# A change to a kernel

A Trainium2 kernel in raw Bass. Each change is traced through the code before it is run; then its result is given, and at the end why.

## The inputs

From the reference program:

~~~python
D_MODEL = 1024
BATCH = 1
SEQ = 1024
DEPTH = 1
DEC_BATCH = 8
DEC_SEQ = 8
PAST_LEN = 8192
PAGE_SIZE = 128
N_BRANCH = 4
W_BR = D_MODEL // 2
POOL_WINDOWS = (2, 4, 8, 16)
N_POOL_GROUPS = 4
POOL_GW = W_BR // N_POOL_GROUPS
POOL_PREV = max(POOL_WINDOWS) - 1
SCONV_K = 3
CCONV_K = 31
CHUNK = 128
N_SGU_GROUPS = 4
SGU_GW = W_BR // N_SGU_GROUPS
N_MEM = 256
N_XHEADS = 4
XHEAD_DIM = D_MODEL // N_XHEADS
D_FF = 4 * D_MODEL
EPS = 1e-6
SPLIT_POINTS = (W_BR, 2 * W_BR, 3 * W_BR, 4 * W_BR, 6 * W_BR, 8 * W_BR)
PROJ_W = 8 * W_BR + N_BRANCH * D_MODEL
kernel_name = 'gated_parallel_pool_conv_sgu_conformer_decoder_step'
~~~

The reference program's inputs, by name, type and shape:

~~~text
x_prompt: float32 [1, 1024, 1024]
x_sample: float32 [8, 8, 1024]
state_pool: float32 [1, 8, 15, 512]
state_sconv: float32 [1, 8, 2, 512]
state_cconv: float32 [1, 8, 30, 512]
cache_mem_k: float32 [1, 8, 256, 4, 256]
cache_mem_v: float32 [1, 8, 256, 4, 256]
mem_prompt: float32 [1, 256, 1024]
norm_mix_g: float32 [1, 1024]
w_in: float32 [1, 1024, 8192]
pool_w: float32 [1, 4, 128, 128]
pool_scale: float32 [1, 512]
sconv_w: float32 [1, 3, 512]
sgu_ln_g: float32 [1, 512]
sgu_ln_b: float32 [1, 512]
sgu_w: float32 [1, 4, 128, 128]
sgu_b: float32 [1, 4, 128]
cconv_w: float32 [1, 31, 512]
cconv_b: float32 [1, 512]
cconv_ln_g: float32 [1, 512]
cconv_ln_b: float32 [1, 512]
w_branch: float32 [1, 4, 512, 1024]
b_gate: float32 [1, 4, 1024]
w_mix_out: float32 [1, 1024, 1024]
norm_x_g: float32 [1, 1024]
norm_mem_g: float32 [1, 1024]
w_xq: float32 [1, 1024, 1024]
w_xk: float32 [1, 1024, 1024]
w_xv: float32 [1, 1024, 1024]
w_xo: float32 [1, 1024, 1024]
norm_ffn_g: float32 [1, 1024]
w_ff1: float32 [1, 1024, 4096]
w_ff2: float32 [1, 4096, 1024]
norm_f_g: float32 [1024]
~~~

## The kernel

This version passes the check below. Parts that the changes do not touch are left out, as marked.

~~~python
from contextlib import ExitStack
import concourse.bass as bass
from concourse import mybir
F32 = mybir.dt.float32
F32R = mybir.dt.float32r
ALU = mybir.AluOpType
ACT = mybir.ActivationFunctionType
AX_X = mybir.AxisListType.X
P = 128
D_MODEL = 1024
SEQ = 1024
DEC_B, DEC_L = 8, 8
N_SAMPLE = DEC_B * DEC_L
T = SEQ + N_SAMPLE
W_BR = 512
KT = D_MODEL // P
CT = W_BR // P
N_MEM = 256
MT = N_MEM // P
HEADS = 4
# ... lines 21 to 24 left out
SCONV_K, CCONV_K = 3, 31
TOK_TILES = [(i * P, min(P, T - i * P)) for i in range(9)]
# ... lines 27 to 38 left out
PHASE1 = ([("D", 0), ("D", 1)] + [("CV", g) for g in range(4)] +
# ... lines 40 to 42 left out
S_CU = len(PHASE1)
S_A = S_CU + 12
S_B = S_A + 4
S_GATE = S_B + 12
S_MIX = S_GATE + 48
S_Q = S_MIX + 8
S_XO = S_Q + 8
# ... lines 50 to 70 left out
AUX = {name: n for n, name in enumerate(AUX_ORDER)}
RING_XT, RING_C, RING_A, RING_B, RING_D = 0, 9, 13, 17, 21
RING_OF = {2: RING_C, 0: RING_A, 1: RING_B, 3: RING_D}
Y_PARTS = [(0, 5 * P), (5 * P, 6 * P), (6 * P, 8 * P)]
# ... lines 75 to 82 stand in the diff
    def link(self, ins):
        self.n += 1
        ins.then_inc(self.sem, 1)
        self.eng.wait_ge(self.sem, self.n)
# ... lines 87 to 90 left out
def _build(nc, a, o, scratch, ctx):
# ... lines 92 to 94 left out
    def S(name):
        return ctx.enter_context(nc.semaphore(name))
# ... lines 97 to 101 left out
    w_raw = at("w_raw", [P, 2, 1024], o_w)
    w_hi = at("w_hi", [P, 2, 1024], o_w + 8192, F32R)
    w_lo = at("w_lo", [P, 2, 1024], o_w + 16384, F32R)
# ... lines 105 to 138 left out
    v_tok = at("v_tok", [P, 9, W_BR], oV)
# ... lines 140 to 155 left out
    ln_g = at("ln_g", [P, W_BR], o_t)
    ln_b = at("ln_b", [P, W_BR], o_t + 2048)
# ... lines 158 to 161 left out
    bn_mv = small[:, 72:90].rearrange("p (t s) -> p t s", t=9)
    v_rstd = small[:, 91:100]
# ... lines 164 to 214 left out
    ready = [S("acc0_ready"), S("acc1_ready")]
    drained = [S("acc0_drained"), S("acc1_drained")]
# ... lines 217 to 222 stand in the diff
    setup_in, maps_in, vec_in, bd_in, ws_masked = (S("setup_in"), S("maps_in"), S("vec_in"), S("bd_in"),
                                                    S("ws_masked"))
# ... lines 225 to 230 left out
    v_var, v_std, v_norm = S("v_var"), S("v_std"), S("v_norm")
# ... lines 232 to 275 left out
    def hsplit(t):
        if t < 9:
            t0, tw = TOK_TILES[t]
# ... lines 279 to 294 left out
    block = ctx.enter_context(nc.Block())
    @block.sync
# ... lines 297 to 303 stand in the diff
            if n >= 4:
                m = n - 4
                if m < 11:
                    sp.wait_ge(xn_ready, m + 1)
                else:
                    sp.wait_ge(aux_ready, AUX[f"x{m - 11}"] + 1)
            sp.dma_start(xring[0:x_height(t), n % 4, :], x_rows(t)).then_inc(x_in[n % 4], 16)
        for n in range(4):
            load_x(n, n)
        def load(dst, src, sem=setup_in):
            sp.dma_start(dst, src, allow_slow_non_contiguous=True).then_inc(sem, 16)
        def first_slab(z):
            kind, j = PHASE1[z]
# ... lines 317 to 340 left out
        for ct in range(CT):
            slab(S_CU + 3 * ct, w_in[:, :, (IN_CU + ct) * P:(IN_CU + ct + 1) * P])
            for j in range(2):
                g, q = ct // 2, 2 * (ct % 2) + j
                slab(S_CU + 3 * ct + 1 + j, w_sq["w_xv"][:, 2 * q:2 * q + 2, W_BR * g:W_BR * g + W_BR], kts=2)
        for ct in range(CT):
            slab(S_A + ct, w_in[:, :, (IN_A + ct) * P:(IN_A + ct + 1) * P])
        for ct in range(CT):
            for j, col in enumerate((IN_BH, IN_BC, IN_BB)):
                slab(S_B + 3 * ct + j, w_in[:, :, (col + ct) * P:(col + ct + 1) * P])
        def gate_slabs(q, k, i=None, step=0):
            for j, (what, mm) in enumerate((("g", 0), ("g", 1), ("p", 0), ("g", 2), ("g", 3), ("p", 2))):
                z = S_GATE + 12 * q + 6 * step + j
                col = (4 * step + mm) * P + ((IN_G + 8 * k) * P if what == "g" else 0)
                if i is not None:
                    col = sp.snap(i * 4 * P + col)
                if what == "g":
# ... lines 358 to 363 stand in the diff
                    gate_slabs(q, k, step=step)
            else:
                with sp.Fori(0, 2) as i:
                    gate_slabs(q, k, i)
        def square(z0, w, m0, m1):
            with sp.Fori(0, (m1 - m0) // 2) as i:
                for j in range(2):
                    col = sp.snap(i * 2 * P + (m0 + j) * P)
# ... lines 372 to 374 left out
        sp.wait_ge(ready[n % 2], n // 2 + 1)
# ... lines 376 to 388 left out
        sp.wait_ge(kv_stored, 8 * 16)
        for n in range(4):
            if n < 3:
                sp.wait_ge(xs_used, n + 1)
            else:
                sp.wait_ge(ready[(N_Q + 7) % 2], (N_Q + 7) // 2 + 1)
            kv_load(n)
        square(S_XO, w_sq["w_xo"], 0, 2)
        for n in (5, 4, *range(6, 18)):
            if n == 4:
                sp.wait_ge(pv_ready, 16)
            elif n == 5:
                sp.wait_ge(at_vl, 1)
            elif n < 14:
                sp.wait_ge(ks_t, n - 5)
            else:
                sp.wait_ge(so_ready, n - 13)
# ... lines 406 to 413 left out
        sp.wait_ge(ready[n % 2], n // 2 + 1)
        sp.dma_start(gf[:, :], a["norm_f_g"].unsqueeze(0).broadcast_to([P, D_MODEL])).then_inc(gf_in, 16)
        square(S_FF + 56, w_ff2[3], 2, 8)
        for t, (t0, tw) in enumerate(TOK_TILES):
            sp.wait_ge(y_ready, t + 1)
            dst = o["y_prompt"][0][t0:t0 + tw, :] if t < 8 else o["y_sample"].rearrange("b l d -> (b l) d")
            sp.dma_start(dst, y_tok[0:tw, t, :]).then_inc(y_out[t % 4], 16)
        for j in range(4):
            sp.wait_ge(y_out[j], 16 * len(range(j, 9, 4)))
    @block.gpsimd
    def _(pool):
# ... lines 425 to 429 left out
        chain.link(nc.gpsimd.memset(bd_raw[:, :, :], 0.0))
# ... lines 431 to 435 left out
        def split(z, i=None):
            pool.wait_ge(w_in_dram[z % 2], 16 * (z // 2 + 1) if i is None else i * 16 + 16 * (z // 2 + 1))
            if i is not None:
                pool.wait_ge(w_begun, i * 2 + z)
            for half in range(2):
# ... lines 441 to 447 stand in the diff
        split(0)
        pool.wait_ge(bd_in, 16 * DEC_B)
        pool.wait_ge(setup_in, SETUP)
        nc.gpsimd.affine_select(out=ws_raw[:, :, :], in_=ws_raw[:, :, :], compare_op=ALU.is_ge, fill=0.0, base=0,
                                pattern=[[0, HEADS], [-1, P]], channel_multiplier=1).then_inc(ws_masked, 1)
        nc.gpsimd.affine_select(out=bd_raw[:, :, :], in_=bd_raw[:, :, :], compare_op=ALU.is_ge, fill=0.0, base=0,
                                pattern=[[0, HEADS], [-1, N_SAMPLE]], channel_multiplier=1).then_inc(ws_masked, 1)
        for t in range(11):
            pool.wait_ge(hhi_done, t + 1)
            pool.wait_ge(*scaled_tile(t))
            hi, lo = hsplit(t)
            fb = fbuf[:, t % 2, 0:KT * x_height(t)].rearrange("p (k n) -> p k n", k=KT)
# ... lines 460 to 468 stand in the diff
                                ALU.mult).then_inc(at_vh, 1)
        pool.wait_ge(at_vh, 1)
        nc.gpsimd.tensor_tensor(flat(v_lo[:, :, :]), kvring[:, 1, :], flat(v_hi[:, :, :]).bitcast(F32),
                                ALU.subtract).then_inc(at_vl, 1)
# ... lines 473 to 478 left out
        with pool.Fori(0, (S_END - S_XO) // 2) as i:
            for j in range(2):
                split(S_XO + j, i)
    @block.tensor
    def _(pe):
        tr = nc.tensor.transpose
        mmul = nc.tensor.matmul
        def take(n, i=None, per=0):
            if i is None:
                if n >= 2:
                    pe.wait_ge(drained[n % 2], n // 2)
            else:
                pe.wait_ge(drained[n % 2], i * (per // 2) + n // 2)
# ... lines 492 to 494 left out
        def terms(slot, ofs, r_hi, r_lo):
# ... lines 496 to 503 stand in the diff
            acc = pset(n)
            first = wait_slab
            for kt in range(kts):
                if wait_slab and kt in (0, kts // 2):
                    wait_half(z, int(kt > 0), i, per_z)
                if arrive is not None:
                    pe.wait_ge(arrive[0], arrive[1] + kt + 1)
                o0 = kt * P if ofs is None else ofs(kt)
                for e, (w, r) in enumerate(terms(z % 2, o0, r_hi, r_lo)):
                    for c, (c0, cw) in enumerate(CHUNKS):
                        mm = mmul(acc[:, c, 0:cw], w, r[:, kt, c0:c0 + cw],
                                  start=(kt == 0 and e == 0), stop=(kt == kts - 1 and e == 2))
                        if first:
                            mm.then_inc(w_begun, 1)
# ... lines 518 to 532 left out
        def product_chunk(n, z, c, r_hi, r_lo, between=None, kts=range(KT), free=False):
# ... lines 534 to 536 left out
            for kt in kts:
                if c == 0 and kt in (0, KT // 2):
                    wait_half(z, int(kt > 0))
                for e, (w, r) in enumerate(terms(z % 2, kt * P, r_hi, r_lo)):
                    mm = mmul(pset(n)[:, c, 0:cw], w, r[:, kt, c0:c0 + cw],
                              start=(kt == 0 and e == 0), stop=(kt == KT - 1 and e == 2))
                    if c == 0 and kt == 0 and e == 0:
                        mm.then_inc(w_begun, 1)
# ... lines 545 to 547 left out
        def square_sum(name, n, count):
            take_aux(name)
            pe.wait_ge(sumsq, count)
# ... lines 551 to 557 left out
        def kv_group(name, z, quarter):
# ... lines 559 to 561 left out
            for kk in range(2):
                wait_half(z, kk)
                kt = 2 * quarter + kk
                for e, (m, w) in enumerate(((mem_hi, w_hi), (mem_lo, w_hi), (mem_hi, w_lo))):
                    for mt in range(MT):
# ... lines 567 to 569 left out
                        if kk == 0 and e == 0 and mt == 0:
                            mm.then_inc(w_begun, 1)
# ... lines 572 to 593 left out
        def tails(name, head, count):
            take_aux(name)
            pe.wait_ge(tails_ready, count)
# ... lines 597 to 632 left out
        def first_chunk(c, half=None):
# ... lines 634 to 667 left out
        for z, (kind, j) in enumerate(PHASE1):
# ... lines 669 to 698 left out
        for ct in range(CT):
# ... lines 700 to 842 left out
        product_chunk(N_XO, S_XO, 2, mv_hi, mv_lo).then_inc(ready[N_XO % 2], 1)
# ... lines 844 to 874 left out
        def last_rows(G):
            pe.wait_ge(last_added, G + 1)
            for t in Y_GROUPS[G]:
                t0, tw = TOK_TILES[t]
# ... lines 879 to 891 left out
    def _(act):
        chain = Chain(act, act_step)
        def copy(out, in_, **kw):
            return nc.scalar.activation(out, in_, ACT.Copy, **kw)
        def wait_ready(n, i=None, per=0):
            act.wait_ge(ready[n % 2], n // 2 + 1 if i is None else i * (per // 2) + n // 2 + 1)
        def drain(n, out, func=ACT.Copy, **kw):
            wait_ready(n)
            for s, d in zip(pspans(n), spans(out)):
                ins = nc.scalar.activation(d, s, func, **kw)
# ... lines 902 to 907 stand in the diff
        vectors = [(vec_raw[row:row + a[name].shape[1], :], a[name][0])
                   for name, row in (("cconv_w", VA_CCW), ("sconv_w", VA_SCW))]
# ... lines 910 to 924 left out
        def token_root(t):
            h = x_height(t)
            act.wait_ge(var_done, t + 1)
            nc.scalar.activation(ss[0:h, t:t + 1], ss[0:h, t:t + 1], ACT.Sqrt).then_inc(std_done, 1)
        def token_hi(t):
            act.wait_ge(*scaled_tile(t))
            hi, lo = hsplit(t)
            copy(hi, fbuf[:, t % 2, 0:KT * x_height(t)].rearrange("p (k n) -> p k n", k=KT)).then_inc(hhi_done, 1)
        act.wait_ge(zeros_ready, 1)
        for s_ in range(9 + 3):
# ... lines 935 to 943 left out
            if s_ == 2:
# ... lines 945 to 948 left out
                copy(vec_b[:, :].rearrange("p (r c) -> p r c", c=CT), tables[:, VA_N:nv, :]).then_inc(aux_drained, 1)
            if s_ == 6:
                act.wait_ge(aux_ready, AUX["ws"] + 1)
                copy(flat(ws_t[:, :, :]), PS[:, 2, :])
                copy(flat(bd_t[:, :, :]), PS[0:N_SAMPLE, 5, 0:HEADS * N_SAMPLE]).then_inc(aux_drained, 1)
            if s_ == 8:
                act.wait_ge(aux_ready, AUX["pl"] + 1)
                copy(flat(st_pool[:, :, :]), PS[:, 2, 0:CT * 120])
                copy(flat(st_sc[:, :, :]), PS[:, 5, 0:CT * 16]).then_inc(aux_drained, 1)
# ... lines 958 to 971 left out
        def x_out(t):
            act.wait_ge(aux_ready, AUX[f"x{t}"] + 1)
            ring_free(t)
            t0, tw = TOK_TILES[t]
            copy(oring[:, t % 2, 0:KT * tw], flat(PS[:, 6:8, :])[:, 0:KT * tw]).then_inc(aux_drained, 1)
            act.wait_ge(aux_drained, AUX[f"x{t}"] + 1)
            act.dma_start(xt_dram[:, :, t0:t0 + tw].rearrange("k p t -> p k t"),
                          oring[:, t % 2, 0:KT * tw].rearrange("p (k t) -> p k t", k=KT)).then_inc(outs[t % 2], 16)
        def v_rows(g):
# ... lines 981 to 984 left out
            copy(v_tok[0:N_SAMPLE, 8, g * P:(g + 1) * P], PS[0:N_SAMPLE, 6, 0:P]).then_inc(aux_drained, 1)
        def store_ring(k, dst, ready_sem, count):
            act.wait_ge(ready_sem, count)
            act.dma_start(dst, oring[:, k % 2, :]).then_inc(outs[k % 2], 16)
        def store_rows(aux_name, stage, head, new, out_prompt, out_sample):
            act.wait_ge(aux_ready, AUX[aux_name] + 1)
            copy(stage[:, 0, :], PS[0:N_SAMPLE, 6, :])
            copy(stage[0:head, 1, :], PS[0:head, 7, :]).then_inc(aux_drained, 1)
# ... lines 993 to 997 left out
        def kv_rows(which, g):
# ... lines 999 to 1003 left out
            copy(flat(kv_out[:, :, :]), flat(PS[:, 6:8, :])).then_inc(aux_drained, 1)
            act.wait_ge(aux_drained, AUX[name] + 1)
            out = o["mem_k_prompt" if which == 0 else "mem_v_prompt"][0, 0].rearrange("m h d -> m (h d)")
# ... lines 1007 to 1013 stand in the diff
                    act.wait_ge(drained[n % 2], n // 2 + 1)
# ... lines 1015 to 1017 left out
                drain(N_OF["D", j], tmp[2][:, :], ACT.Sigmoid)
                if j == 0:
# ... lines 1020 to 1028 stand in the diff
                    x_out(3)
                else:
                    v_rows(j - 1)
                    for t in {1: (4, 5), 2: (6,), 3: (7,)}[j]:
                        x_out(t)
                drain(N_OF["CV", j], vring[:, j % 2, :], ACT.Gelu_apprx_tanh)
# ... lines 1035 to 1045 stand in the diff
            if g >= 1:
# ... lines 1047 to 1052 stand in the diff
            n = N_A_IN[g]
            if g >= 2:
# ... lines 1055 to 1059 left out
            copy(eheads(e, POOL_H), st_pool[:, g, :].rearrange("p (b l) -> p b l", b=DEC_B))
            for s, d in zip(ppieces(n), epieces(e, POOL_H)):
# ... lines 1062 to 1067 stand in the diff
                extend(g + 1)
            else:
                drain(N_B_H[0], b_h[:, :])
            ring_free(RING_A + g)
# ... lines 1072 to 1077 stand in the diff
            if i is None:
                if u >= 1:
# ... lines 1080 to 1086 left out
        def stage_hi(u, i=None):
            q, ct = u // 4, u % 4
            if i is None:
                act.wait_ge(stage_in, 16 * (u + 1))
                copy(br_hi[q % 2][:, ct, :], stage_of(q)).then_inc(br_hi_done, 1)
            else:
                act.wait_ge(stage_in, i * 32 + 16 * (u + 1))
                copy(flat(br_hi[q % 2][:, bass.ds(i * 2 + ct, 1), :]), stage_of(q)).then_inc(br_hi_done, 1)
        for ct in range(CT):
# ... lines 1096 to 1108 stand in the diff
                    if c >= 2:
                        act.wait_ge(dn_acc, c - 1)
                    nc.scalar.activation(tmp[2 if c == 0 else 0][:, :], slots_d[:, c, 0:T],
                                         ACT.Square).then_inc(dn_sq, 1)
            if ct == 2:
                act.wait_ge(dn_var, 1)
                nc.scalar.activation(tmp[2][:, :], tmp[2][:, :], ACT.Sqrt).then_inc(dn_std, 1)
        store_ring(RING_B + 3, br_dram[1, 3], ring_full, CT)
        for ct in range(CT):
# ... lines 1118 to 1152 left out
        def residual_tiles(ph, n0):
            with act.Fori(0, 4) as i:
                for j in range(2):
# ... lines 1156 to 1161 left out
                    copy(flat(xs_hi[:, bass.ds(i * 2 + j, 1), :]), tmp[1][:, :]).then_inc(xs_hi_done, 1)
        def root(ph):
            act.wait_ge(r_var, ph + 1)
            nc.scalar.activation(tmp[0][:, :], tmp[0][:, :], ACT.Sqrt).then_inc(r_std, 1)
        residual_tiles(0, N_MIX)
        root(0)
        def query_hi(m, n, i=None):
            act.wait_ge(drained[n % 2], n // 2 + 1 if i is None else i + (n // 2 + 1))
            dst = mv_hi[:, m, :] if i is None else flat(mv_hi[:, bass.ds(i * 2 + m, 1), :])
            copy(dst, tmp[1 + m % 2][:, :]).then_inc(mv_hi_done, 1)
# ... lines 1172 to 1177 left out
        for g in range(4):
            act.wait_ge(at_t, g + 1)
            copy(flat(kt_hi[:, 2 * g:2 * g + 2, :]), PS[:, K_BANKS[g], :]).then_inc(at_kh, 1)
# ... lines 1181 to 1183 left out
        for v in range(32 + 7):
# ... lines 1185 to 1191 left out
            if 1 <= v <= 32:
                u = v - 1
                act.wait_ge(rs_ready, u + 1)
                copy(probs[:, u % 4, :], probs[:, u % 4, :], scale=sm[:, 12 + u % 4:13 + u % 4]).then_inc(p_ready, 1)
            if v - 3 in ATTEND:
                G, dt = ATTEND[v - 3]
                h, t0 = G // 2, 512 * (G % 2)
                act.wait_ge(pv_ready, 2 * G + dt + 1)
                copy(mv_hi[:, 2 * h + dt, t0:t0 + 512], PS[:, 6 + dt, :]).then_inc(o_hi, 1)
# ... lines 1201 to 1208 left out
        for b in range(DEC_B):
# ... lines 1210 to 1212 left out
            copy(flat(kt_s[:, b % 2, 0:4, :]), flat(PS[:, 0:2, :])).then_inc(ks_a, 1)
# ... lines 1214 to 1219 left out
        copy(p_s[:, :].rearrange("p (h d) -> p h d", h=HEADS), PS[0:N_SAMPLE, 4:8, 0:HEAD_DIM]).then_inc(so_copied, 1)
        act.wait_ge(so_t, 1)
        copy(mv_hi[:, :, SEQ:T], PS[:, 3, :].rearrange("p (k t) -> p k t", k=KT)).then_inc(so_hi, 1)
        residual_tiles(1, N_XO)
        root(1)
        def hidden(m, n, count, i=None):
            act.wait_ge(drained[n % 2], n // 2 + 1 if i is None else i + (n // 2 + 1))
            act.wait_ge(hid_ready, count if i is None else i * 2 + count)
            nc.scalar.activation(tmp[2][:, :], tmp[1][:, :], ACT.Square).then_inc(relu_done, 1)
            act.wait_ge(relu_done, count + 1 if i is None else i * 2 + (count + 1))
            dst = mv_hi[:, m, :] if i is None else flat(mv_hi[:, bass.ds(i * 2 + m, 1), :])
            copy(dst, tmp[2][:, :]).then_inc(hid_hi, 1)
# ... lines 1232 to 1241 left out
        def y_squares(part, tiles):
            f0, f1 = Y_PARTS[part]
            for t in tiles:
                tw, k = TOK_TILES[t][1], 9 * part + t
                if k >= 2:
                    act.wait_ge(fs_sq, k - 1)
                nc.scalar.activation(junk[0:tw, k % 2, f0:f1], y_tok[0:tw, t, f0:f1], ACT.Square,
                                     accum_out=fst[0:tw, part, t:t + 1]).then_inc(fs_sq, 1)
        for m in range(KT - 1):
# ... lines 1251 to 1254 left out
            copy(y_tok[0:N_SAMPLE, 8, m * P:(m + 1) * P], PS[0:N_SAMPLE, 6, 0:P]).then_inc(aux_drained, 1)
# ... lines 1256 to 1260 left out
        for G, tiles in enumerate(Y_GROUPS):
# ... lines 1262 to 1273 left out
            nc.scalar.activation(f, f, ACT.Sqrt).then_inc(fs_std, 1)
    @block.vector
    def _(dve):
        chain = Chain(dve, dve_step)
        link = chain.link
        v = nc.vector
        taps = [0]
        def wait_ready(n, i=None, per=0):
            dve.wait_ge(ready[n % 2], n // 2 + 1 if i is None else i * (per // 2) + n // 2 + 1)
# ... lines 1283 to 1288 left out
        def token_scaled(t):
# ... lines 1290 to 1298 left out
            v.tensor_tensor(fbuf[:, t % 2, 0:KT * h].rearrange("p (k n) -> p k n", k=KT),
                            tile_psum(t)[:, 0:KT * h].rearrange("p (k n) -> p k n", k=KT),
                            gain, ALU.mult).then_inc(scaled_tile(t)[0], 1)
        def token_normalised(t):
# ... lines 1303 to 1307 left out
            v.tensor_scalar(xn[0:h, t % 2, :], xring[0:h, t % 4, :], ss[0:h, t:t + 1], None,
                            ALU.mult).then_inc(xn_ready, 1)
        for s_ in range(11 + 2):
            if s_ < 11:
                h = x_height(s_)
                dve.wait_ge(sq_done, s_ + 1)
                v.tensor_scalar(ss[0:h, s_:s_ + 1], ss[0:h, s_:s_ + 1], 1.0 / D_MODEL, EPS, ALU.mult,
                                ALU.add).then_inc(var_done, 1)
# ... lines 1316 to 1322 left out
        for ct in range(CT):
            ins = v.memset(slots_d[:, ct + 1, 0:CCONV_H], 0.0)
        link(ins)
        def conv_taps(count):
            for _ in range(count):
                ct, j = taps[0] // CCONV_K, taps[0] % CCONV_K
                taps[0] += 1
                acc, ext = slots_d[:, ct, 0:T], slots_d[:, ct + 1, :]
                w = va(VA_CCW + j, ct)
                pairs = ((acc[:, 0:SEQ], ext[:, j:j + SEQ]),
                         (acc[:, SEQ:T].rearrange("p (b l) -> p b l", b=DEC_B), eseq(ext, CCONV_H, j)))
                for dst, src in pairs:
                    if j == 0:
                        ins = v.tensor_scalar(dst, src, w, va(VA_CCB, ct), ALU.mult, ALU.add)
                    else:
                        ins = v.scalar_tensor_tensor(out=dst, in0=src, scalar=w, in1=dst, op0=ALU.mult, op1=ALU.add)
                if j == CCONV_K - 1:
                    ins.then_inc(conv_done, 1)
# ... lines 1341 to 1350 stand in the diff
            dve.wait_ge(drained[n_b % 2], n_b // 2 + 1)
            ext = slots_d[:, ct + 1, :]
            for s, g, d in zip(ppieces(n), pieces(tmp[2]), epieces(ext, CCONV_H)):
                ins = v.tensor_tensor(d, s, g, ALU.mult)
            ins.then_inc(drained[n % 2], 1)
# ... lines 1356 to 1361 stand in the diff
                link(ins)
                for t, (t0, tw) in enumerate(TOK_TILES):
                    ins = v.bn_aggr(bn_mv[0:tw, t, :], bn[0:tw, t, :])
                link(ins)
                v.tensor_scalar(v_rstd.unsqueeze(2), bn_mv[:, :, 1:2], EPS, None, ALU.add).then_inc(v_var, 1)
# ... lines 1367 to 1384 stand in the diff
            acc, dst = flat(pset(n)), oring[:, k % 2, :]
            v.tensor_tensor(dst[:, 0:SEQ].rearrange("p (n t) -> p n t", n=8),
                            acc[:, 0:SEQ].rearrange("p (n t) -> p n t", n=8),
                            bias_s[:, g, :].unsqueeze(1).broadcast_to([P, 8, P]), ALU.add)
            v.tensor_tensor(dst[:, SEQ:T].rearrange("p (n t) -> p n t", n=DEC_B),
                            acc[:, SEQ:T].rearrange("p (n t) -> p n t", n=DEC_B),
                            bias_s[:, g, 0:DEC_L].unsqueeze(1).broadcast_to([P, DEC_B, DEC_L]),
# ... lines 1392 to 1398 stand in the diff
        dve.wait_ge(state_out, 16 * (2 + 9 + 1))
        for j in range(2):
            ins = v.memset(ext_a[:, j, 0:POOL_H], 0.0)
        link(ins)
        for g in range(CT):
# ... lines 1404 to 1408 left out
            for lv in range(g + 1):
# ... lines 1410 to 1412 left out
                link(v.tensor_tensor(dst[:, lo:EXT_A], src[:, lo:EXT_A], src[:, lo - s:EXT_A - s], ALU.add))
# ... lines 1414 to 1420 left out
            for dst, sm_, x_ in pairs:
                ins = v.scalar_tensor_tensor(out=dst, in0=sm_, scalar=1.0 / w, in1=x_, op0=ALU.mult,
                                             op1=ALU.subtract)
            link(ins)
# ... lines 1425 to 1430 stand in the diff
            if i is None:
                dve.wait_ge(br_hi_done, u + 1)
# ... lines 1433 to 1437 left out
            v.tensor_tensor(lo, stage_of(q), hi.bitcast(F32), ALU.subtract).then_inc(br_lo_done, 1)
        conv_taps(TAPS_B[0])
        dve.wait_ge(aux_ready, AUX["tail_a"] + 1)
# ... lines 1441 to 1446 stand in the diff
            for s, g, d in zip(ppieces(n_c), pieces(b_h), epieces(ext_b, SCONV_H)):
                ins = v.tensor_tensor(d, s, g, ALU.mult)
# ... lines 1449 to 1454 stand in the diff
                for dst, src in ((acc[:, 0:SEQ], ext_b[:, j:j + SEQ]),
                                 (acc[:, SEQ:T].rearrange("p (b l) -> p b l", b=DEC_B), eseq(ext_b, SCONV_H, j))):
                    if j == 0:
                        ins = v.tensor_scalar(dst, src, w, None, ALU.mult)
                    else:
                        ins = v.scalar_tensor_tensor(out=dst, in0=src, scalar=w, in1=dst, op0=ALU.mult, op1=ALU.add)
                link(ins)
            if ct == 0:
                conv_taps(TAPS_B[1])
                for c in range(1, CT):
                    ins = v.tensor_tensor(tmp[2][:, :], slots_d[:, 0, 0:T] if c == 1 else tmp[2][:, :],
                                          slots_d[:, c, 0:T], ALU.add)
# ... lines 1467 to 1490 left out
            for s, x_, d in zip(pspans(nb_), spans(acc), spans(oring[:, k % 2, :])):
                ins = v.tensor_tensor(d, s, x_, ALU.mult)
# ... lines 1493 to 1496 left out
            if ct == 2:
                dve.wait_ge(dn_std, 1)
# ... lines 1499 to 1511 stand in the diff
        dve.sem_inc(gated, 1)
        for q in range(4):
            with dve.Fori(0, 2) as i:
                for mm_ in range(4):
# ... lines 1516 to 1521 left out
                    for s, d in zip(pspans(n), spans(g_t)):
                        ins = v.tensor_tensor(d, s, d, ALU.mult)
# ... lines 1524 to 1528 left out
                    else:
                        v.tensor_tensor(m_t, m_t, g_t[:, :], ALU.add).then_inc(gated, 1)
                    if q < 3 and j == 1:
                        stage_lo(4 * (q + 1) + mm_ // 2, i)
                    if q == 3:
                        dve.wait_ge(mv_hi_done, i * 4 + (mm_ + 1))
                        v.tensor_tensor(flat(mv_lo[:, bass.ds(i * 4 + mm_, 1), :]), m_t,
                                        flat(mv_hi[:, bass.ds(i * 4 + mm_, 1), :]).bitcast(F32),
                                        ALU.subtract).then_inc(mv_lo_done, 1)
        def residual_tiles(ph, n0, row):
# ... lines 1539 to 1541 left out
            with dve.Fori(0, 4) as i:
                for j in range(2):
# ... lines 1544 to 1551 left out
                    v.tensor_scalar(tmp[1][:, :], x_f, vec_b[:, bass.ds(i * 2 + (4 * row + j), 1)], None,
                                    ALU.mult).then_inc(scaled, 1)
                    dve.wait_ge(res_sq, i * 2 + (8 * ph + j + 1))
                    v.tensor_tensor(tmp[0][:, :], tmp[0][:, :], tmp[2][:, :], ALU.add).then_inc(sumsq, 1)
# ... lines 1556 to 1558 left out
                    v.tensor_tensor(flat(xs_lo[:, bass.ds(i * 2 + j, 1), :]), tmp[1][:, :],
                                    flat(xs_hi[:, bass.ds(i * 2 + j, 1), :]).bitcast(F32),
                                    ALU.subtract).then_inc(xs_lo_done, 1)
        def inverse_rms(ph, n):
            dve.wait_ge(aux_ready, AUX[f"sum{ph}"] + 1)
            v.tensor_scalar(tmp[0][:, 0:SEQ], flat(PS[:, 6:8, :]), 1.0 / D_MODEL, EPS, ALU.mult,
                            ALU.add).then_inc(aux_drained, 1)
            wait_ready(n)
            dve.wait_ge(aux_drained, AUX[f"sum{ph}"] + 1)
            v.tensor_scalar(tmp[0][:, SEQ:T], pset(n)[:, 2, CW:CW + N_SAMPLE], 1.0 / D_MODEL, EPS, ALU.mult,
                            ALU.add).then_inc(r_var, 1)
# ... lines 1570 to 1576 left out
        def query(m, n, count, i=None):
# ... lines 1578 to 1584 left out
            dve.wait_ge(mv_hi_done, count + 1 if i is None else i * 2 + (count + 1))
            hi = mv_hi[:, m, :] if i is None else flat(mv_hi[:, bass.ds(i * 2 + m, 1), :])
            lo = mv_lo[:, m, :] if i is None else flat(mv_lo[:, bass.ds(i * 2 + m, 1), :])
            v.tensor_tensor(lo, t_[:, :], hi.bitcast(F32), ALU.subtract).then_inc(mv_lo_done, 1)
# ... lines 1589 to 1593 left out
        for g in range(4):
            dve.wait_ge(at_kh, g + 1)
            v.tensor_tensor(flat(kt_lo[:, 2 * g:2 * g + 2, :]), PS[:, K_BANKS[g], :],
                            flat(kt_hi[:, 2 * g:2 * g + 2, :]).bitcast(F32), ALU.subtract).then_inc(at_kl, 1)
        scale = HEAD_DIM ** -0.5
        def row_max(u):
# ... lines 1600 to 1602 left out
            v.tensor_scalar(sm[:, 4 + k:5 + k], sm[:, k:k + 1], -scale, None, ALU.mult).then_inc(mx_ready, 1)
        def masked_query(b):
# ... lines 1605 to 1609 left out
            v.tensor_tensor(q3[:, :, DEC_L * b:DEC_L * (b + 1)], mv_hi[:, :, s0:s0 + DEC_L].bitcast(F32),
                            mv_lo[:, :, s0:s0 + DEC_L].bitcast(F32), ALU.add).then_inc(qm_ready, 1)
        row_max(0)
        for w_ in range(32 + 8):
# ... lines 1614 to 1623 left out
            if w_ - 4 in ATTEND:
                G, dt = ATTEND[w_ - 4]
                h, t0 = G // 2, 512 * (G % 2)
                dve.wait_ge(o_hi, 2 * G + dt + 1)
                v.tensor_tensor(mv_lo[:, 2 * h + dt, t0:t0 + 512], PS[:, 6 + dt, :],
                                mv_hi[:, 2 * h + dt, t0:t0 + 512].bitcast(F32), ALU.subtract).then_inc(o_lo, 1)
            if 3 <= w_ <= 34:
# ... lines 1631 to 1633 left out
                v.tensor_tensor(pt_lo[G % 2][:, :, c0:c0 + P],
                                PS[:, 4 + u % 2, 0:2 * P].rearrange("p (m t) -> p m t", m=2),
                                pt_hi[G % 2][:, :, c0:c0 + P].bitcast(F32), ALU.subtract).then_inc(pt_lo_done, 1)
# ... lines 1637 to 1646 left out
        v.tensor_scalar(sm[0:n64, 20:24], sm[0:n64, 16:20], -scale, None, ALU.mult).then_inc(sm_mx, 1)
        dve.wait_ge(sm_e, HEADS)
# ... lines 1649 to 1661 left out
        v.tensor_tensor(mv_lo[:, :, SEQ:T], PS[:, 3, :].rearrange("p (k t) -> p k t", k=KT),
                        mv_hi[:, :, SEQ:T].bitcast(F32), ALU.subtract).then_inc(so_lo, 1)
        residual_tiles(1, N_XO, VB_FFN)
        inverse_rms(1, N_FF)
        def hidden(m, n, count, i=None):
# ... lines 1667 to 1671 left out
            dve.wait_ge(hid_hi, count + 1 if i is None else i * 2 + (count + 1))
# ... lines 1673 to 1715 left out
        def y_scaled(G):
            for t in Y_GROUPS[G]:
                tw = TOK_TILES[t][1]
# ... lines 1719 to 1767 left out
~~~

## The check

Each version is built for the chip and then run in the instruction-level simulator with its race detector on. The run must end, and the outputs must be finite and agree with the reference within bounds. A version can fail by a data race, a semaphore race, a deadlock, NaN or inf, wrong values, a read of memory that it has not written, or a refusal by the build. The simulator fills memory that was never written with NaN and refuses most reads of bytes that still belong to an earlier tile. The race detector takes semaphore waits and drains, with what follows from them, as order. Queue order serves between TensorE's matmuls and transposes, except in the row-tile case below; on another engine it does not order a compute instruction's write after an earlier compute instruction's read, whatever the distance. It also counts as data races, when nothing orders them, two engines on one PSUM bank and 32-partition quadrant, reads included; two matmuls from different row tiles of one tiling mode into one bank and quadrant; and two Pool instructions in which different Q7 cores both read or both write the same 16 partitions, the cores being counted from each operand's start partition. A wait on an engine's compute instruction covers its earlier compute instructions. Most reads of SBUF or PSUM bytes last written under another tensor's name are refused, padding included.

## Change 1, to the kernel above

~~~diff
--- before.py
+++ after.py
@@ -75,8 +75,12 @@
 Y_GROUPS = [[0, 1], [2, 3, 4], [5, 6, 7, 8]]
 ATTEND = {min(4 * G + 6 + 2 * dt, 34 + dt): (G, dt) for G in range(8) for dt in range(2)}
 K_BANKS = [6, 7, 4, 5]
-TAPS_D, TAPS_CU, TAPS_A, TAPS_B = [31, 10, 11, 11], [10, 10, 10, 10], [5, 4, 0, 0], [12, 0, 0]
-assert sum(TAPS_D + TAPS_CU + TAPS_A + TAPS_B) == CT * CCONV_K
+Z_LANES = 3
+TAPS_D = {3: 7, 4: 7, 5: 7, 6: 5, 7: 5, 14: 7, 16: 3, 18: 8, 21: 3}
+TAPS_CU = [(2, 7)] * HEADS
+TAPS_A = [6, 5, 4, 3]
+TAPS_B = [8, 10]
+assert sum(TAPS_D.values()) + sum(sum(t) for t in TAPS_CU) + sum(TAPS_A + TAPS_B) == CT * CCONV_K
 class Chain:
     def __init__(self, eng, sem):
         self.eng, self.sem, self.n = eng, sem, 0
@@ -217,6 +221,13 @@
     aux_ready, aux_drained = S("aux_ready"), S("aux_drained")
     w_in_dram = [S("w_raw0"), S("w_raw1")]
     w_hi_done, w_split, w_begun = S("w_hi_done"), S("w_split"), S("w_begun")
+    lane_hi, lane_split = S("lane_hi"), S("lane_split")
+    def pooled_slabs(z):
+        return z if z < Z_LANES else z - (S_GATE - Z_LANES)
+    def split_done(z, half=1):
+        if Z_LANES <= z < S_GATE:
+            return lane_split, z - Z_LANES + 1
+        return w_split, 2 * pooled_slabs(z) + half + 1
     act_step, dve_step, pool_step = S("act_step"), S("dve_step"), S("pool_step")
     ident_ready, ones_ready, zeros_ready = S("ident_ready"), S("ones_ready"), S("zeros_ready")
     x_in = [S(f"x_in{i}") for i in range(4)]
@@ -297,7 +308,10 @@
     def _(sp):
         def slab(z, src, i=None, per=0, kts=KT):
             if i is not None or z >= 2:
-                sp.wait_ge(w_split, 2 * (z - 1) if i is None else i * (2 * per) + 2 * (z - 1))
+                if i is None:
+                    sp.wait_ge(*split_done(z - 2))
+                else:
+                    sp.wait_ge(w_split, i * (2 * per) + 2 * (pooled_slabs(z) - 1))
             dst = w_raw[:, z % 2, :].rearrange("p (k n) -> p k n", k=kts)
             sp.dma_start(dst, src).then_inc(w_in_dram[z % 2], 16)
         def load_x(n, t):
@@ -358,6 +372,7 @@
                     slab(z, w_in[:, :, bass.ds(col, P)], i, 6)
                 else:
                     slab(z, w_branch[k][:, :, bass.ds(col, 2 * P)], i, 6, kts=CT)
+        sp.wait_ge(*split_done(S_GATE - 1))
         for q, k in enumerate(BRANCHES):
             if k == 0:
                 for step in range(2):
@@ -441,7 +456,7 @@
                 cols = slice(512 * half, 512 * half + 512)
                 nc.gpsimd.tensor_tensor(w_hi[:, z % 2, cols], w_raw[:, z % 2, cols],
                                         ones[:, 0:1].broadcast_to([P, 512]), ALU.mult).then_inc(w_hi_done, 1)
-                count = 2 * z + half + 1
+                count = 2 * pooled_slabs(z) + half + 1
                 pool.wait_ge(w_hi_done, count if i is None else i * 4 + count)
                 nc.gpsimd.tensor_tensor(w_lo[:, z % 2, cols], w_raw[:, z % 2, cols],
                                         w_hi[:, z % 2, cols].bitcast(F32), ALU.subtract).then_inc(w_split, 1)
@@ -460,9 +475,12 @@
             nc.gpsimd.tensor_tensor(lo, fb, hi.bitcast(F32), ALU.subtract).then_inc(hlo_done, 1)
             if t == 8:
                 split(1)
-        with pool.Fori(0, S_XO // 2 - 1) as i:
+        for z in range(2, Z_LANES):
+            pool.wait_ge(w_begun, z)
+            split(z)
+        with pool.Fori(0, (S_XO - S_GATE) // 2) as i:
             for j in range(2):
-                split(2 + j, i)
+                split(S_GATE + j, i)
         pool.wait_ge(kv_in[1], 16)
         pool.wait_ge(ready[(N_Q + 7) % 2], (N_Q + 7) // 2 + 1)
         nc.gpsimd.tensor_tensor(flat(v_hi[:, :, :]), kvring[:, 1, :], ones[:, 0:1].broadcast_to([P, MT * D_MODEL]),
@@ -496,8 +514,8 @@
             wh, wl = w_hi[:, slot, ofs:ofs + P], w_lo[:, slot, ofs:ofs + P]
             return ((wh, r_hi), (wh, r_lo), (wl, r_hi))
         def wait_half(z, half, i=None, per_z=0):
-            count = 2 * z + half + 1
-            pe.wait_ge(w_split, count if i is None else i * (2 * per_z) + count)
+            sem, count = split_done(z, half)
+            pe.wait_ge(sem, count if i is None else i * (2 * per_z) + count)
         def product(n, z, r_hi, r_lo, i=None, per_n=0, per_z=0, kts=KT, ofs=None, wait_slab=True, arrive=None,
                     between=None, signal=True, used=None):
             take(n, i, per_n)
@@ -902,6 +920,12 @@
             ins.then_inc(drained[n % 2], 1)
         def load(dst, src, sem):
             act.dma_start(dst, src, allow_slow_non_contiguous=True).then_inc(sem, 16)
+        def slab_hi(z):
+            if not Z_LANES <= z < S_GATE:
+                return
+            act.wait_ge(w_in_dram[z % 2], 16 * (z // 2 + 1))
+            act.wait_ge(w_begun, z)
+            copy(w_hi[:, z % 2, :], w_raw[:, z % 2, :]).then_inc(lane_hi, 1)
         def ring_free(k):
             if k >= 2:
                 act.wait_ge(outs[k % 2], 16 * (k // 2))
@@ -1007,7 +1031,11 @@
             for dst in (out, kv_dram[which]):
                 act.dma_start(dst[:, g * W_BR:(g + 1) * W_BR].rearrange("(m p) c -> p m c", p=P),
                               kv_out[:, :, :]).then_inc(kv_stored, 16)
-        for kind, j in PHASE1:
+        for z, (kind, j) in enumerate(PHASE1):
+            slab_hi(z + 1)
+            if kind == "D" and j == 4:
+                act.wait_ge(v_var, 1)
+                nc.scalar.activation(v_rstd, v_rstd, ACT.Sqrt).then_inc(v_std, 1)
             if kind == "D" and j % 2 == 0:
                 if j > 0:
                     n = N_OF["D", j - 1]
@@ -1020,9 +1048,6 @@
                     memory_hi_and_states()
                     x_out(0)
                     x_out(1)
-                if j == 2:
-                    act.wait_ge(v_var, 1)
-                    nc.scalar.activation(v_rstd, v_rstd, ACT.Sqrt).then_inc(v_std, 1)
             if kind == "CV":
                 if j == 0:
                     x_out(2)
@@ -1035,11 +1060,16 @@
             if kind == "K" and j % 4 == 3:
                 kv_rows(0, j // 4)
         for g in range(HEADS):
+            z = S_CU + 3 * g
+            slab_hi(z + 1)
             if g >= 2:
                 act.wait_ge(sgu_out, g - 1)
             drain(N_CU + 2 * g, vring[:, g % 2, :], ACT.Gelu_apprx_tanh)
             if g == 0:
                 store_rows("tail_d", tail_d, CCONV_H, DEC_L, o["new_cconv_prompt"], o["new_cconv_sample"])
+            slab_hi(z + 2)
+            slab_hi(z + 3)
+            if g == 0:
                 act.wait_ge(v_norm, 9)
                 act.dma_start(o["sgu_v_sample"][0].rearrange("b l w -> (b l) w"),
                               v_tok[0:N_SAMPLE, 8, :]).then_inc(state_out, 16)
@@ -1047,6 +1077,7 @@
                 store_ring(RING_C + g - 1, br_dram[2, g - 1], sgu_out, g)
             if g % 2 == 1:
                 kv_rows(1, g // 2)
+        slab_hi(S_A + 1)
         act.wait_ge(kv_stored, 8 * 16)
         act.wait_ge(state_out, 16 * (2 + 9 + 1))
         def extend(g):
@@ -1062,6 +1093,7 @@
                 ins = copy(d, s)
             ins.then_inc(drained[n % 2], 1)
         extend(0)
+        slab_hi(S_A + 2)
         store_ring(RING_C + 3, br_dram[2, 3], sgu_out, 4)
         for g in range(CT):
             if g + 1 < CT:
@@ -1072,6 +1104,7 @@
             n = N_A_MAP[g]
             drain(n, oring[:, (RING_A + g) % 2, :], scale=va(VA_PSC, g))
             store_ring(RING_A + g, br_dram[0, g], drained[n % 2], n // 2 + 1)
+            slab_hi(S_A + 3 + g)
         def stage_load(u, i=None):
             q, ct = u // 4, u % 4
             k = BRANCHES[q]
@@ -1096,13 +1129,16 @@
             if ct == 0:
                 store_rows("tail_a", tail_a, POOL_H, DEC_L, o["new_pool_prompt"], o["new_pool_sample"])
             else:
+                slab_hi(S_B + 3 * ct + 1)
                 n = N_B_C[ct - 1]
                 act.wait_ge(drained[n % 2], n // 2 + 1)
                 drain(N_B_H[ct], b_h[:, :])
+                slab_hi(S_B + 3 * ct + 2)
             stage_load(ct)
             stage_hi(ct)
             if ct >= 1:
                 store_ring(RING_B + ct - 1, br_dram[1, ct - 1], ring_full, ct)
+            slab_hi(S_B + 3 * ct + 3)
             if ct == 1:
                 act.wait_ge(dn_mean, 1)
                 for c in range(CT):
@@ -1341,10 +1377,24 @@
                     dve.wait_ge(conv_done, ct + 1)
                 else:
                     link(ins)
+        def slab_lo(z):
+            if not Z_LANES <= z < S_GATE:
+                return
+            dve.wait_ge(lane_hi, z - Z_LANES + 1)
+            v.tensor_tensor(w_lo[:, z % 2, :], w_raw[:, z % 2, :], w_hi[:, z % 2, :].bitcast(F32),
+                            ALU.subtract).then_inc(lane_split, 1)
+            conv_taps(TAPS_D.get(z, 0))
         def keep_tails(ext, head, ct):
             v.tensor_copy(tailbuf[:, ct, 0:head], ext[:, SEQ:SEQ + head])
             v.tensor_copy(tailbuf[:, ct, CCONV_H:].rearrange("p (b l) -> p b l", b=DEC_B),
                           eseq(ext, head, head)).then_inc(tails_ready, 1)
+        def v_normalised(t0):
+            for t in range(t0, t0 + 3):
+                tw = TOK_TILES[t][1]
+                vt = v_tok[0:tw, t, :]
+                link(v.tensor_scalar(vt, vt, bn_mv[0:tw, t, 0:1], v_rstd[0:tw, t:t + 1], ALU.subtract, ALU.mult))
+                link(v.tensor_tensor(vt, vt, ln_g[0:tw, :], ALU.mult))
+                v.tensor_tensor(vt, vt, ln_b[0:tw, :], ALU.add).then_inc(v_norm, 1)
         for ct in range(CT):
             n, n_b = N_OF["D", 2 * ct + 1], N_OF["D", 2 * ct]
             wait_ready(n)
@@ -1356,6 +1406,7 @@
             dve.wait_ge(drained[n % 2], n // 2 + 1)
             keep_tails(ext, CCONV_H, ct)
             if ct == 1:
+                slab_lo(11)
                 dve.wait_ge(aux_drained, AUX["v3b"] + 1)
                 for t, (t0, tw) in enumerate(TOK_TILES):
                     ins = v.bn_stats(bn[0:tw, t, :], v_tok[0:tw, t, :])
@@ -1367,18 +1418,34 @@
                 dve.wait_ge(v_std, 1)
                 link(v.reciprocal(v_rstd, v_rstd))
                 dve.wait_ge(late_in, 32)
-            if ct >= 1:
-                for t in range(3 * ct - 3, 3 * ct):
-                    tw = TOK_TILES[t][1]
-                    vt = v_tok[0:tw, t, :]
-                    link(v.tensor_scalar(vt, vt, bn_mv[0:tw, t, 0:1], v_rstd[0:tw, t:t + 1], ALU.subtract, ALU.mult))
-                    link(v.tensor_tensor(vt, vt, ln_g[0:tw, :], ALU.mult))
-                    v.tensor_tensor(vt, vt, ln_b[0:tw, :], ALU.add).then_inc(v_norm, 1)
-            conv_taps(TAPS_D[ct])
+                slab_lo(12)
+            if ct == 0:
+                for z in range(3, 11):
+                    slab_lo(z)
+            if ct == 1:
+                v_normalised(0)
+                slab_lo(13)
+                slab_lo(14)
+            if ct == 2:
+                slab_lo(15)
+                v_normalised(3)
+                for z in range(16, 19):
+                    slab_lo(z)
+            if ct == 3:
+                slab_lo(19)
+                slab_lo(20)
+                v_normalised(6)
+                slab_lo(21)
         dve.wait_ge(maps_in, 32)
         for g in range(HEADS):
             n = N_CU + 2 * g + 1
             k = RING_C + g
+            z = S_CU + 3 * g
+            if g >= 1:
+                slab_lo(z + 1)
+            slab_lo(z + 2)
+            conv_taps(TAPS_CU[g][0])
+            slab_lo(z + 3)
             wait_ready(n)
             dve.wait_ge(drained[(n - 1) % 2], (n - 1) // 2 + 1)
             dve.wait_ge(outs[k % 2], 16 * (k // 2))
@@ -1392,7 +1459,8 @@
                             ALU.add).then_inc(drained[n % 2], 1)
             dve.wait_ge(drained[n % 2], n // 2 + 1)
             v.tensor_tensor(dst, dst, vring[:, g % 2, :], ALU.mult).then_inc(sgu_out, 1)
-            conv_taps(TAPS_CU[g])
+            conv_taps(TAPS_CU[g][1])
+        slab_lo(S_A + 1)
         dve.wait_ge(aux_drained, AUX["V1"] + 1)
         dve.wait_ge(aux_drained, AUX["tail_d"] + 1)
         dve.wait_ge(kv_stored, 8 * 16)
@@ -1425,6 +1493,7 @@
             link(v.tensor_tensor(pooled[:, 0:w - 1], src[:, POOL_H:POOL_H + w - 1], inv_cnt[:, 0:w - 1], ALU.mult))
             v.tensor_tensor(pooled[:, 0:w - 1], pooled[:, 0:w - 1], e[:, POOL_H:POOL_H + w - 1],
                             ALU.subtract).then_inc(pool_in_ready, 1)
+            slab_lo(S_A + 2 + g)
             conv_taps(TAPS_A[g])
         def stage_lo(u, i=None):
             q, ct = u // 4, u % 4
@@ -1441,6 +1510,7 @@
         link(v.memset(ext_b[:, 0:SCONV_H], 0.0))
         for ct in range(CT):
             nh, n_c, nb_ = N_B_H[ct], N_B_C[ct], N_B_B[ct]
+            slab_lo(S_B + 3 * ct + 2)
             wait_ready(n_c)
             dve.wait_ge(drained[nh % 2], nh // 2 + 1)
             v.tensor_copy(eheads(ext_b, SCONV_H), st_sc[:, ct, :].rearrange("p (b l) -> p b l", b=DEC_B))
@@ -1449,6 +1519,7 @@
             ins.then_inc(drained[n_c % 2], 1)
             dve.wait_ge(drained[n_c % 2], n_c // 2 + 1)
             keep_tails(ext_b, SCONV_H, ct)
+            slab_lo(S_B + 3 * ct + 3)
             acc = vring[:, 0, :]
             for j in range(SCONV_K):
                 w = va(VA_SCW + j, ct)
@@ -1499,13 +1570,12 @@
                 link(v.reciprocal(tmp[2][:, :], tmp[2][:, :]))
                 for c in range(CT):
                     v.tensor_tensor(slots_d[:, c, 0:T], slots_d[:, c, 0:T], tmp[2][:, :], ALU.mult).then_inc(dn_y, 1)
-            if ct == 0:
-                conv_taps(TAPS_B[2])
             if ct == 1:
                 for c in range(1, CT):
                     dve.wait_ge(dn_sq, c + 1)
                     v.tensor_tensor(tmp[2][:, :], tmp[2][:, :], tmp[0][:, :], ALU.add).then_inc(dn_acc, 1)
                     dve.wait_ge(dn_acc, c)
+            slab_lo(S_B + 3 * ct + 4)
         assert taps[0] == CT * CCONV_K
         for j in range(2):
             dve.wait_ge(outs[j], 16 * len(range(j, 25, 2)))
~~~

### Trace

1. The diff, in order.
   - Tap tables become per-slab, with `Z_LANES = 3`.
   - New semaphores `lane_hi`, `lane_split`; helpers `pooled_slabs`, `split_done`.
   - SP `slab` waits on `split_done(z - 2)`, or on a remapped `w_split` count in loops; one wait is added before the gate slabs.
   - Pool `split` remaps `w_hi_done`; its loop is cut to slab 2 and slabs from `S_GATE`.
   - PE `wait_half` uses `split_done`.
   - ACT gains `slab_hi` (w_raw to w_hi) at many places; the `v_std` root moves from D2 to D4.
   - DVE gains `slab_lo` (w_lo), with taps moved and `v_normalised` factored out.

2. Slab numbering. DVE's last phase-1 call is `slab_lo(21)`, and g=0 goes on with `slab_lo(z + 2)`, so S_CU = 20 is needed. PHASE1 holds D0..D7, CV0..3 and K with two groups of four: 8+4+8 = 20. Hence S_A=32, S_B=36, S_GATE=48, S_MIX=96, S_Q=104, S_XO=112.

3. Tap sum. TAPS_D 7+7+7+5+5+7+3+8+3 = 52; CU 4·9 = 36; A 18; B 18. The total is 124 = 4·31. Is any tap run before its extension exists? Slabs 3..7 give 31 taps, all of conv 0, after ct=0 has written slot 1. Slabs 14, 16, 18, 21 give 21 taps of conv 1, after ct=1 has written slot 2. CU finishes conv 1 and does 26 of conv 2; A brings 5 and then 13 of conv 3; B's 8+10 finish before the sum for the mean is formed in ct=0. The order holds.

4. Does each lane cover every slab 3..47 once, in order? ACT: phase 1 gives 3..20; g=0 gives 21,22,23; g=1 24..26; g=2 27..29; g=3 30..32; then 33, 34; the A loop 35..38; B ct=0 39; ct=1 40,41,42; ct=2 43,44,45; ct=3 46,47 and 48, which returns. DVE: 3..10; 11,12,13,14; 15..18; 19,20,21; g=0 22,23; g=1 24..26; g=2 27..29; g=3 30..32; 33; A 34..37; B ct=0 38,39,40; ct=1 41,42,43; ct=2 44,45,46; ct=3 47, with 48 and 49 returning. Both give 45, so `lane_hi` and `lane_split` equal z-2 after slab z, as `z - Z_LANES + 1` says.

5. Pool counts. Slabs 0, 1, 2 leave w_hi_done = w_split = 6. Slab 48: pooled 3, count 7. Loop i=1, j=0: 4+7 = 11, four more, right. There are 32 trips, the last covering slabs 110 and 111: pooled 65, 66. S_XO: pooled 67, count 135 after 134. `w_begun` waits `i * 2 + z` with z=48, and `w_in_dram[0]` waits 16·25 = 400, for the 25th even slab. All agree.

6. SP reuse of w_raw. z=2 waits w_split 2, z=3 waits 4, z=4 waits 6, z=5 waits lane_split 1. In a gate loop z=48 waits only w_split 2·(3-1) = 4, which says nothing of slab 46. Is slot 0 overwritten too early? The added `sp.wait_ge(*split_done(S_GATE - 1))` waits lane_split 45, covering slabs 46 and 47. z=50 waits 8, meaning slab 48. DVE's split comes after `lane_hi`, so ACT's read of w_raw is covered as well.

7. w_hi and w_lo reuse. `slab_hi(z)` waits w_begun z: slab z-1's first matmul has completed, and the Trainium skill's TensorE page states that matmuls complete in program order, so slab z-2 is done. DVE's w_lo write is ordered behind that through `lane_hi`. Pool's slab 48 waits w_begun 48, and PE waited on lane_split before slab 46, so DVE's read of w_hi slot 0 is ordered. The handover from Pool slab 1 to ACT slab 3 is ordered by the same chain. The DMA data reaches DVE through ACT's wait and `lane_hi`. These close.

8. Operands. ACT Copy from fp32 w_raw into F32R w_hi has the form of the existing `copy(hi, ...)`; the DVE subtract takes a same-partition-start SBUF pair. Both are [P,1024] to [P,1024] and legal.

9. Does the v_std move deadlock? DVE now does `slab_lo(11)`, then bn and v_var, then waits v_std. ACT must have issued hi(11) before it blocks on v_var, so D4 must stand at z ≥ 10. ACT's preceding hi(z+1) needs slab z begun, and DVE has done only slabs up to 11, so z ≤ 11 is needed. The rest of PHASE1 is left out. An order D2,D3,K,K,D4,D5,K,K,D6,D7,K.. puts D4 at 10 and fits every other placement: D3 at most 10, D5 at most 14, D7 at most 18. The printed lines do not prove it, but `slab_lo(11)` before and `slab_lo(12)` after the wait match this window.

10. Cycles in phase 1 under that order. DVE before draining D5 needs lo(14), so slab 13 begun; slabs 12 and 13 are K groups in aux banks, which need no pset. ACT at 14 waits hi(15), so slab 14 begun, whose set needs D4 drained, already done by ACT. No ring appears.

11. Cycles in CU. ACT g=0: hi(21) needs slab 20 begun, which the D6 drain allows. The tail_d store precedes hi(22); v_norm 9 precedes lo(21) on DVE. ACT g=1: hi(25) needs lo(24), which DVE does after sgu 0; sgu 0 needs neither. `store_ring` at g=1 needs sgu_out 1, already given. Slab 27's aux needs kv_rows(1,0), issued before hi(28).

12. Cycles in A and B. hi(35) comes after map 0 drains and needs slab 34 begun; DVE's lo(34) follows pool 0, which map 0 needs too. hi(38) needs slab 37, and lo(37) follows pool 3. B ct=1: hi(41) needs lo(40), the end of DVE ct=0, which depends on stage_hi(0), issued earlier by ACT. hi(42) precedes the squares, and DVE needs hi(42) before dn_acc. ct=2: hi(45) before the dn_var wait needs lo(44), the start of DVE ct=2. ct=3: hi(47) needs lo(46). No cycle in the printed lines; where PE places the tail_a transpose is left out.

13. Weighing. The riskiest new access is the first gate DMA into w_raw slot 0, closed by `sp.wait_ge(*split_done(S_GATE - 1))`. The remaining risk is a deadlock through the unprinted PHASE1 order or the aux placement. All counts agree exactly, so the forecast is a pass.

Verdict before the run: it passes the check (chance of passing: 80 in 100).

### Result

The version passed the check.

## Why change 1 passed

A near version failed with a semaphore race:

~~~text
SemaphoreRace: Activation (I-10734) increments semaphore 108:w_hi_done from 6 to 8 and is not ordered after Pool (I-962)'s wait for it >= 6, which can be met by Pool (I-960) (incremented it to 6) and also by this update: on hardware the wait may pass after either.
~~~

From that version to this one:

~~~diff
--- before.py
+++ after.py
@@ -222,4 +222,11 @@
     w_in_dram = [S("w_raw0"), S("w_raw1")]
     w_hi_done, w_split, w_begun = S("w_hi_done"), S("w_split"), S("w_begun")
+    lane_hi, lane_split = S("lane_hi"), S("lane_split")
+    def pooled_slabs(z):
+        return z if z < Z_LANES else z - (S_GATE - Z_LANES)
+    def split_done(z, half=1):
+        if Z_LANES <= z < S_GATE:
+            return lane_split, z - Z_LANES + 1
+        return w_split, 2 * pooled_slabs(z) + half + 1
     act_step, dve_step, pool_step = S("act_step"), S("dve_step"), S("pool_step")
     ident_ready, ones_ready, zeros_ready = S("ident_ready"), S("ones_ready"), S("zeros_ready")
@@ -302,5 +309,8 @@
         def slab(z, src, i=None, per=0, kts=KT):
             if i is not None or z >= 2:
-                sp.wait_ge(w_split, 2 * (z - 1) if i is None else i * (2 * per) + 2 * (z - 1))
+                if i is None:
+                    sp.wait_ge(*split_done(z - 2))
+                else:
+                    sp.wait_ge(w_split, i * (2 * per) + 2 * (pooled_slabs(z) - 1))
             dst = w_raw[:, z % 2, :].rearrange("p (k n) -> p k n", k=kts)
             sp.dma_start(dst, src).then_inc(w_in_dram[z % 2], 16)
@@ -363,4 +373,5 @@
                 else:
                     slab(z, w_branch[k][:, :, bass.ds(col, 2 * P)], i, 6, kts=CT)
+        sp.wait_ge(*split_done(S_GATE - 1))
         for q, k in enumerate(BRANCHES):
             if k == 0:
@@ -446,5 +457,5 @@
                 nc.gpsimd.tensor_tensor(w_hi[:, z % 2, cols], w_raw[:, z % 2, cols],
                                         ones[:, 0:1].broadcast_to([P, 512]), ALU.mult).then_inc(w_hi_done, 1)
-                count = 2 * z + half + 1
+                count = 2 * pooled_slabs(z) + half + 1
                 pool.wait_ge(w_hi_done, count if i is None else i * 4 + count)
                 nc.gpsimd.tensor_tensor(w_lo[:, z % 2, cols], w_raw[:, z % 2, cols],
@@ -504,6 +515,6 @@
             return ((wh, r_hi), (wh, r_lo), (wl, r_hi))
         def wait_half(z, half, i=None, per_z=0):
-            count = 2 * z + half + 1
-            pe.wait_ge(w_split, count if i is None else i * (2 * per_z) + count)
+            sem, count = split_done(z, half)
+            pe.wait_ge(sem, count if i is None else i * (2 * per_z) + count)
         def product(n, z, r_hi, r_lo, i=None, per_n=0, per_z=0, kts=KT, ofs=None, wait_slab=True, arrive=None,
                     between=None, signal=True, used=None):
@@ -915,5 +926,5 @@
             act.wait_ge(w_in_dram[z % 2], 16 * (z // 2 + 1))
             act.wait_ge(w_begun, z)
-            copy(w_hi[:, z % 2, :], w_raw[:, z % 2, :]).then_inc(w_hi_done, 2)
+            copy(w_hi[:, z % 2, :], w_raw[:, z % 2, :]).then_inc(lane_hi, 1)
         def ring_free(k):
             if k >= 2:
@@ -1370,7 +1381,7 @@
             if not Z_LANES <= z < S_GATE:
                 return
-            dve.wait_ge(w_hi_done, 2 * z + 2)
+            dve.wait_ge(lane_hi, z - Z_LANES + 1)
             v.tensor_tensor(w_lo[:, z % 2, :], w_raw[:, z % 2, :], w_hi[:, z % 2, :].bitcast(F32),
-                            ALU.subtract).then_inc(w_split, 2)
+                            ALU.subtract).then_inc(lane_split, 1)
             conv_taps(TAPS_D.get(z, 0))
         def keep_tails(ext, head, ct):
~~~

The place most likely to break is the handover from Pool to Activation at slab 3. Pool's `split(2)` increments `w_hi_done` to 5, then `w_split` to 5, then `w_hi_done` to 6, and waits for 6 before its second subtract. The tensor engine's first slab 2 matmul needs only half 0, `w_split` 5, and it raises `w_begun` to 3. Activation's slab 3 copy waits for `w_begun` 3 and the slab's DMA, which waits for `w_split` 4. None of these follows Pool's wait for 6.

In the near version that copy ended in `.then_inc(w_hi_done, 2)`. The message shows this: Activation moves the semaphore from 6 to 8, unordered with Pool's wait for `>= 6`. Started from 5, it could meet that wait before Pool's own multiply had finished.

Here the copy ends in `.then_inc(lane_hi, 1)` and the vector subtract in `.then_inc(lane_split, 1)`. So `w_hi_done` and `w_split` have Pool as their sole incrementer, and each lane semaphore has one too. `pooled_slabs` and `split_done` rebase the counts. `sp.wait_ge(*split_done(S_GATE - 1))` restores what the rebased gate waits no longer say about slabs 46 and 47.

The deciding rule is that a wait may not be meetable by an increment ordered neither after it nor after the increments it counts; the message names such an increment as not ordered after Pool's wait.

The trace in hindsight. The forecast was right. Step 5 (counts), step 6 (the wait before the gate slabs) and step 7 (buffer reuse) carried it. The trace never asked whether another engine's increment could meet Pool's `w_hi_done` wait; it listed `lane_hi` and `lane_split` and checked their counts, without naming what their separation prevents. Step 2 takes S_CU = 20 from the printed slab calls and fits the left-out part of PHASE1 to it; steps 9 and 10 rest on a guessed PHASE1 order; the first claim of step 11, that the D6 drain lets slab 20 begin, and the aux placement in step 12 rest on left-out lines. The pass settles those deadlock doubts for the simulator; a chip run is not run.

To carry over. When part of a producer's work moves to another engine, check for each old counting semaphore whether the new engine's increment is ordered, for every wait of the old one, after that wait or after the increments it counts. A consumer released by the first half of a slab does not order the producer's second-half wait.
